# A change to a kernel

A Trainium2 kernel in raw Bass. Each change is traced through the code before it is run; then its result is given, and at the end why.

## The inputs

From the reference program:

~~~python
D_MODEL = 1024
BATCH = 1
SEQ = 128
DEPTH = 2
DEC_BATCH = 1
DEC_SEQ = 256
PAST_LEN = 128
GRID_W = 64
N_EVEN = (DEPTH + 1) // 2
N_ODD = DEPTH // 2
D_CONV = D_MODEL // 2
CONV_W = 3
MLA_HEADS = 8
NOPE_DIM = 64
ROPE_DIM = 32
V_DIM = (D_MODEL // 2) // MLA_HEADS
QK_DIM = NOPE_DIM + ROPE_DIM
Q_RANK = 3 * D_MODEL // 8
KV_RANK = D_MODEL // 4
AX_FREQS = ROPE_DIM // 4
ROPE_BASE = 10000.0
Q_BLOCK = 128
EV_SPLITS = [D_CONV, 2 * D_CONV, 3 * D_CONV, 3 * D_CONV + Q_RANK, 3 * D_CONV + Q_RANK + KV_RANK]
EV_IN = 3 * D_CONV + Q_RANK + KV_RANK + ROPE_DIM
EV_MIX = D_CONV + MLA_HEADS * V_DIM
CHUNK = 128
D_GM = D_MODEL
GM_GROUPS = 8
GM_CH = D_GM // GM_GROUPS
N_EXPERTS = 16
N_GROUPS = 4
EXP_PER_GROUP = N_EXPERTS // N_GROUPS
TOP_K = 2
D_EXPERT = D_MODEL // 4
EPS = 1e-6
kernel_name = "hybrid_flow_prefix_conv_mla_gmlp_moe"
_drawn_inputs = setup_inputs
def setup_inputs(seed: int = 0) -> dict:
    key = jax.random.key(seed)
    ks = iter(jax.random.split(key, 40))
    nrm = lambda shape, sc: jax.random.normal(next(ks), shape, jnp.float32) * sc
    D = D_MODEL
    return {
        "x_prompt": nrm((BATCH, SEQ, D), 1.0),
        "x_sample": nrm((DEC_BATCH, DEC_SEQ, D), 1.0),
        "cache_ckv": nrm((DEC_BATCH, N_EVEN, PAST_LEN, KV_RANK), 1.0),
        "cache_krope": nrm((DEC_BATCH, N_EVEN, PAST_LEN, ROPE_DIM), 1.0),
        "c": nrm((DEC_BATCH, D), 1.0),
        "c_ctx": nrm((D,), 1.0),
        "w_ada": nrm((DEPTH, D, 6 * D), 0.5 * D ** -0.5),
        "b_ada": nrm((DEPTH, 6 * D), 0.02),
        "g_mix": 1.0 + nrm((DEPTH, D), 0.02),
        "g_ffn": 1.0 + nrm((DEPTH, D), 0.02),
        "g_final": 1.0 + nrm((D,), 0.02),
        "ev_w_in": nrm((N_EVEN, D, EV_IN), D ** -0.5),
        "conv_w": nrm((N_EVEN, CONV_W, D_CONV), CONV_W ** -0.5),
        "q_norm_g": 1.0 + nrm((N_EVEN, Q_RANK), 0.02),
        "w_q_up": nrm((N_EVEN, Q_RANK, MLA_HEADS * QK_DIM), Q_RANK ** -0.5),
        "kv_norm_g": 1.0 + nrm((N_EVEN, KV_RANK), 0.02),
        "w_kv_up": nrm((N_EVEN, KV_RANK, MLA_HEADS * (NOPE_DIM + V_DIM)), KV_RANK ** -0.5),
        "ev_w_out": nrm((N_EVEN, EV_MIX, D), EV_MIX ** -0.5),
        "gm_w_in": nrm((N_ODD, D, 2 * D_GM), D ** -0.5),
        "gm_v_g": 1.0 + nrm((N_ODD, D_GM), 0.02),
        "gm_w_s": nrm((N_ODD, GM_GROUPS, CHUNK, CHUNK), CHUNK ** -0.5),
        "gm_b_s": 1.0 + nrm((N_ODD, GM_GROUPS, CHUNK), 0.02),
        "gm_w_out": nrm((N_ODD, D_GM, D), D_GM ** -0.5),
        "router_w": nrm((D, N_EXPERTS), D ** -0.5),
        "router_b": nrm((N_EXPERTS,), 0.01),
        "moe_w1": nrm((DEPTH, N_EXPERTS, D, D_EXPERT), D ** -0.5),
        "moe_w3": nrm((DEPTH, N_EXPERTS, D, D_EXPERT), D ** -0.5),
        "moe_w2": nrm((DEPTH, N_EXPERTS, D_EXPERT, D), D_EXPERT ** -0.5),
    }
def setup_inputs(seed=0):
    import zlib
    import numpy as np
    out = dict(_drawn_inputs(seed))
    spreads = {}
    factors = {'cache_krope': 3.249,
     'g_final': 2.916,
     'q_norm_g': 8.0,
     'kv_norm_g': 3.053,
     'gm_v_g': 2.997,
     'gm_b_s': 3.735}
    for name, (base, spread) in spreads.items():
        noise = np.random.default_rng([zlib.crc32(name.encode()), seed]).standard_normal(out[name].shape)
        drawn = base * np.exp(spread * noise) if base else spread * noise
        out[name] = __import__('jax').numpy.asarray(drawn.astype(out[name].dtype))
    for name, factor in factors.items():
        out[name] = (out[name] * factor).astype(out[name].dtype)
    return out
~~~

## The kernel

This version passes the check below. Parts that the changes do not touch are left out, as marked.

~~~python
from contextlib import ExitStack
import numpy as np
import concourse.bass as bass
from concourse import mybir
F32 = mybir.dt.float32
ALU = mybir.AluOpType
ACT = mybir.ActivationFunctionType
AX = mybir.AxisListType
P = 128
D = 1024
KD = D // P
TP, TS = 128, 256
T = TP + TS
NT = T // P
PAST = 128
NKEY = T + PAST
LAYERS = 2
HEADS, NOPE, ROPE, VD = 8, 64, 32, 64
QK = NOPE + ROPE
QR, KVR = 384, 256
NQ, NKV = QR // P, KVR // P
NE, NG, EPG = 16, 4, 4
# ... lines 23 to 29 left out
HALF_TILES = 3 * KD
EV_TILES = 18
# ... lines 32 to 37 left out
CHUNK_AT = {key: n for n, key in enumerate(CHUNKS)}
# ... lines 39 to 43 left out
    return [s + 1] if 2 <= s <= 6 else [], [s] if 3 <= s <= 7 else []
def dispatch_products(l):
    return ([("router", l), ("logits", l)] + [("h_row", l, t, c) for t in range(NT) for c in range(2)]
            + (ada_products([8], [9]) if l == 0 else []) + [("slots", l)])
# ... lines 48 to 55 stand in the diff
       + ([("probs_t", s - 1, 0), ("probs_t", s - 1, 1)] if 1 <= s <= HEADS else [])
       + ([("attend", s - 2)] if s >= 2 else [])]
    + [("mix_out", 0, d) for d in range(KD)] + [("norm", 1), ("ada_row", 8)]
# ... lines 59 to 62 left out
    + [("gm_u", j) for j in range(KD)] + [("spatial", g) for g in range(KD)]
    + [("mix_out", 1, d) for d in range(KD)] + [("norm", 3)] + dispatch_products(1)
    + [("ada_row", 15), ("ada_t", 15)]
# ... lines 66 to 71 stand in the diff
    return PRODUCT_AT[key] % BANKS, PRODUCT_AT[key] // BANKS
def takes(key):
    n = PRODUCT_AT[key]
    return sum(k[0] not in RESIDUALS + SCORES for k in PRODUCTS[n % BANKS:n + 1:BANKS])
def residuals(key):
    return sum(k[0] in RESIDUALS for k in PRODUCTS[:PRODUCT_AT[key] + 1])
def last_user(chunk):
    kind, i = chunk
    if kind == "ada":
        return ("ada_row", i)
# ... lines 82 to 88 stand in the diff
def build(nc, a, out):
    ctx = ExitStack()
    with ctx:
        def sb(name, shape):
            return ctx.enter_context(nc.sbuf_tensor(name, shape, F32))
        def sem(name):
            return ctx.enter_context(nc.semaphore(name))
        bank = [ctx.enter_context(nc.psum_tensor(f"bank{b}", [P, 512], F32)) for b in range(BANKS)]
        ring = sb("ring", [P, SLOTS, SLOT])
        xT = sb("xT", [P, KD, T])
        hT = sb("hT", [P, KD, T])
        qT = hT
# ... lines 101 to 124 stand in the diff
            n = int(np.prod(shape))
            view = work[:, at[0]:at[0] + n]
            at[0] += n
            if len(shape) == 2:
                view = view.rearrange("p (a b) -> p a b", b=shape[1])
            return view
        mixT = carve(KD, T)
        q_a = carve(NQ, T)
        ckvT = carve(NKV, NKEY)
        k_rope = carve(T)
        rope_t = carve(T)
        values = carve(NKEY // P, 512)
# ... lines 137 to 164 left out
            .rearrange("p (t n) -> p t n", n=D)
        zero = sb("zero", [P, D // 4])
        ada_row = sb("ada_row", [P, 2, 2 * P])
# ... lines 168 to 173 stand in the diff
        index = ctx.enter_context(nc.sbuf_tensor("index", [P, LAYERS, 2, NT], mybir.dt.uint32))
# ... lines 175 to 192 stand in the diff
        sm_max = sb("sm_max", [P, 2, 4])
        sm_neg = sb("sm_neg", [P, 2, 4])
        sm_sum = sb("sm_sum", [P, 2, 4])
        sm_inv = sb("sm_inv", [P, 2, 4])
        ring_full = [sem(f"ring_full{s}") for s in range(SLOTS)]
        full = [sem(f"bank_full{b}") for b in range(BANKS)]
        taken = [sem(f"bank_taken{b}") for b in range(BANKS)]
        s_c, s_consts, s_x, s_cache, s_odd = (sem(n) for n in ("c_in", "consts_in", "x_in", "cache_in", "odd_in"))
        s_zeroc, s_ones, s_csil = sem("silu_c_zeroed"), sem("constants_set"), sem("silu_c")
        s_mod = sem("mod_ready")
        s_sq, s_squ = sem("square_ready"), sem("square_used")
        s_norm, s_hs, s_hp = (sem(n) for n in ("norm_ready", "h_sample", "h_prompt"))
        s_qn, s_kn = sem("q_normed"), sem("kv_normed")
        s_qnope, s_qrope, s_krope, s_kropes = (sem(n) for n in ("q_nope", "q_rope", "k_rope_ready", "k_rope_spread"))
        s_even_key = sem("even_key")
        s_max, s_exp, s_prob = sem("neg_max"), sem("exp_done"), sem("probs_ready")
# ... lines 209 to 215 stand in the diff
        s_expert = layered("expert_done")
        s_we, s_dup, s_dsilu, s_dhid, s_dtr, s_dht, s_dn, s_dt = (layered(n) for n in (
            "all_weight", "all_up", "all_silu", "all_hidden", "all_hidden_t", "all_copied", "all_down", "all_summed"))
# ... lines 219 to 223 left out
        s_back = [[sem(f"y_gathered{l}_{t}") for t in range(NT)] for l in range(LAYERS)]
        s_h = [[sem(f"h_loaded{l}_{b}") for b in range(2)] for l in range(LAYERS)]
        s_yst = [[sem(f"y_stored{l}_{b}") for b in range(2)] for l in range(LAYERS)]
        s_chain = sem("vector_step")
        s_achain = sem("scalar_step")
        s_out = sem("stored")
        s_y = sem("y_ready")
# ... lines 231 to 244 left out
        def _(sp):
            def wait_used(n):
                kind, i = CHUNKS[n - SLOTS]
                if kind == "moe":
                    sp.wait_ge(s_expert[i[0]], i[1] + 1)
                else:
# ... lines 251 to 256 stand in the diff
                if kind == "moe" and i[1] == 2:
                    sp.wait_ge(s_sent, 2 * i[0] + 1)
                if (kind, i) == ("gm_in", 0):
                    sp.wait_ge(s_sent, 2)
# ... lines 261 to 263 left out
                sp.dma_start(ring[:, n % SLOTS, 0:src.shape[-1]], src).then_inc(ring_full[n % SLOTS], 16)
            def load_experts(l):
# ... lines 266 to 268 left out
                with sp.Fori(0, NE // SLOTS - 1) as i:
                    for j in range(SLOTS):
                        s = (base + j) % SLOTS
                        sp.wait_ge(s_expert[l], i * SLOTS + (j + 1))
                        sp.dma_start(ring[:, s, :], a["moe"][l, i * SLOTS + (SLOTS + j)]).then_inc(ring_full[s], 16)
            for l in range(LAYERS):
                first = 0 if l == 0 else CHUNK_AT[("moe", (0, NE - 1))] + 1
# ... lines 276 to 279 left out
        def _(pool):
            pool.memset(csil[:, :, :], 0.0).then_inc(s_zeroc, 1)
            for n, width in enumerate((D, QR, KVR)):
                pool.memset(share[:, n, :], 1.0 / width).then_inc(s_ones, 1)
            pool.memset(eps[:, :], EPS).then_inc(s_ones, 1)
            pool.memset(ones_b[:, :], 1.0).then_inc(s_ones, 1)
# ... lines 286 to 292 stand in the diff
            pool.wait_ge(s_zeroed, 16)
            def spread(l):
                for t in range(NT):
                    for c in range(2):
                        key = ("h_row", l, t, c)
                        pool.wait_ge(taken[bank_of(key)[0]], takes(key))
                    for c in range(2):
                        pool.indirect_dma_start(h_slots, bass.IndirectOffsetOnAxis(ap=index[:, l, c, t:t + 1], axis=0),
# ... lines 301 to 319 left out
            for l in range(LAYERS):
                pool.wait_ge(s_index, l + 1)
# ... lines 322 to 340 left out
        def _(act):
            chain = [0]
            def step(ins):
                ins.then_inc(s_achain, 1)
                chain[0] += 1
                act.wait_ge(s_achain, chain[0])
            def product(*key):
                b, turn = bank_of(key)
                act.wait_ge(full[b], turn + 1)
                return bank[b]
            def take(ins, *key):
# ... lines 352 to 362 stand in the diff
            act.activation(csil[:, :, 0:2], cvec[:], ACT.Silu).then_inc(s_csil, 1)
            def squares(q):
                for k in range(KD):
# ... lines 366 to 371 left out
                    act.activation(sq[:, k % 4, :], xT[:, k, :], ACT.Square).then_inc(s_sq, 1)
# ... lines 373 to 376 left out
            def modulate(q):
                act.wait_ge(s_mod, q + 1)
                for k in range(KD):
                    act.wait_ge(s_norm, q * KD + k + 1)
                    act.activation(hT[:, k, 0:TP], hT[:, k, 0:TP], ACT.Identity, bias=mod[:, q, k, 0:1],
                                   scale=gain1[:, q, k, 0:1]).then_inc(s_hp, 1)
            def ada(*chunks):
                for n in chunks:
                    if n >= 2:
                        product("ada_t", n - 2)
                    take(act.activation(ada_row[:, n % 2, :], product("ada_row", n)[:, 0:2 * P], ACT.Identity), "ada_row", n)
            squares(0)
# ... lines 389 to 395 stand in the diff
                wait_taken("ev_in", j)
                src = q_a[:, j, :] if j < NQ else ckvT[:, j - NQ, 0:T]
                if j == 4:
                    act.wait_ge(s_squ, squ_n[0] + 1)
                act.activation(sq[:, j % 4, :], src, ACT.Square).then_inc(s_sq, 1)
            squ_n[0] += NQ - 1 + NKV - 1
            root(q_rstd, "q_norm")
            root(rstd[:, :], "kv_norm")
            act.wait_ge(s_kn, NKV)
            act.dma_start(out["state_ckv"], ckvT[:, :, 0:TP]).then_inc(s_out, 16)
            act.wait_ge(s_krope, 1)
            act.dma_start(out["state_krope"], k_rope[NOPE:QK, 0:TP]).then_inc(s_out, 16)
# ... lines 408 to 413 stand in the diff
            wait_taken("ev_in", EV_TILES - 1)
            act.dma_start(kT[NOPE:QK, :, T:NKEY], a["cache_krope"]).then_inc(s_cache, 16)
            act.activation(kT[NOPE:QK, :, 0:T],
                           k_rope[NOPE:QK, :].rearrange("p (a t) -> p a t", a=1).to_broadcast([ROPE, HEADS, T]),
                           ACT.Identity).then_inc(s_kropes, 1)
# ... lines 419 to 426 stand in the diff
                if h >= 2:
                    product("probs_t", h - 2, 1)
                p0, p1 = product("score", h, 0), product("score", h, 1)
# ... lines 430 to 432 left out
            for s in range(HEADS + 3):
                if s < HEADS:
# ... lines 435 to 446 left out
            def experts_all(l):
                with act.Fori(0, NE // SLOTS) as i:
                    for n in range(SLOTS * NT):
# ... lines 450 to 453 left out
                        act.activation(hiddenT[:, b, :], bank[2 + b][:, 0:F], ACT.Identity).then_inc(s_dht[l], 1)
            def copy_h(l, i, e):
                b = e % 2
                act.wait_ge(s_turn0[l], i * SLOTS + (e + 1))
                act.activation(h_slotT[:, b, 0:512], bank[2][:, :], ACT.Identity).then_inc(s_copy0[l], 1)
# ... lines 459 to 461 left out
            def experts_routed(l):
# ... lines 463 to 465 left out
                def round_(i, static):
                    for j in range(SLOTS):
# ... lines 468 to 470 left out
                        act.activation(hiddenT[:, b, :], bank[6 + b][:, 0:F], ACT.Identity).then_inc(s_ht[l], 1)
# ... lines 472 to 477 left out
                        act.activation(y_slot[:, b, 0:512], bank[4][:, :], ACT.Identity).then_inc(s_y0[l], 1)
# ... lines 479 to 485 left out
                act.wait_ge(s_weight, 2 * l + 2)
                for t in range(NT):
                    act.wait_ge(s_back[l][t], 32)
                    act.activation(moe_out[:, t, :], moe_out[:, t, :], ACT.Identity, scale=weight[:, l, 0, t:t + 1])\
# ... lines 490 to 496 stand in the diff
                        key = ("h_row", l, t, c)
                        take(act.activation(h_rows[:, t, c * 512:c * 512 + 512], product(*key)[:, :], ACT.Identity), *key)
            def moe(l):
                act.wait_ge(s_index, l + 1)
                count = act.value_load(most_i[0:1, l:l + 1], min_val=0, max_val=T)
# ... lines 502 to 512 left out
            act.dma_start(v_gain, a["v_gain"].to_broadcast([P, D])).then_inc(s_odd, 16)
            act.dma_start(b_s, a["b_s"].to_broadcast([P, KD, P])).then_inc(s_odd, 16)
# ... lines 515 to 543 left out
            for k in range(KD):
                act.wait_ge(s_y, k + 1)
                act.dma_start(out["y"][:, k, :], hT[:, k, :]).then_inc(s_out, 16)
            act.wait_ge(s_out, 16 * (KD + 2))
        @block.vector
        def _(dve):
            chain = [0]
            def step(ins):
                ins.then_inc(s_chain, 1)
                chain[0] += 1
                dve.wait_ge(s_chain, chain[0])
            def product(*key):
                b, turn = bank_of(key)
                dve.wait_ge(full[b], turn + 1)
                return bank[b]
            def take(ins, *key):
                ins.then_inc(taken[bank_of(key)[0]], 1)
            def wait_taken(*key):
                dve.wait_ge(taken[bank_of(key)[0]], takes(key))
            def tt(o, x, y, op):
                return dve.tensor_tensor(o, x, y, op)
            def stt(o, x, s, y, op0, op1):
                return dve.scalar_tensor_tensor(out=o, in0=x, scalar=s, in1=y, op0=op0, op1=op1)
            def ada(*chunks):
                for n in chunks:
                    q, at_ = n // 4, n % 4 * ADA_TILES
                    four, two = (product("ada_t", n)[:, i * P:i * P + P].rearrange("p (g s) -> p g s", s=32)[:, :, 0:2]
# ... lines 571 to 576 left out
                    if n % 4 == 2:
                        g = gains[:, q, :].rearrange("p (n a) -> p n a", a=1).to_broadcast([P, KD, 2])
                        stt(gain1[:, q, :, :], mod[:, q, KD:2 * KD, :], 1.0, g, ALU.add, ALU.mult).then_inc(s_mod, 1)
                        dve.wait_ge(s_mod, q + 1)
            def inverse(rms, *key):
                wait_taken(*key)
                step(dve.reciprocal(rms, rms))
            def normalised(q, k):
                tt(hT[:, k, :], xT[:, k, :], rstd[:, :], ALU.mult).then_inc(s_norm, 1)
            def modulated(q, k):
                dve.wait_ge(s_norm, q * KD + k + 1)
                dve.tensor_scalar(hT[:, k, TP:T], hT[:, k, TP:T], gain1[:, q, k, 1:2], mod[:, q, k, 1:2],
                                  ALU.mult, ALU.add).then_inc(s_hs, 1)
            def norm(q):
                inverse(rstd[:, :], "norm", q)
# ... lines 592 to 598 stand in the diff
                else:
                    for k in range(KD):
                        normalised(q, k)
# ... lines 602 to 613 left out
                take(dve.tensor_copy(dst, product("ev_in", j)[:, 0:T]), "ev_in", j)
# ... lines 615 to 617 left out
            wait_taken("ev_in", 5)
            tt(k_rope[NOPE:QK, :], k_rope[NOPE:QK, :], rope_t[NOPE:QK, :], ALU.add).then_inc(s_krope, 1)
            inverse(q_rstd, "q_norm")
            for j in range(NQ):
                stt(q_a[:, j, :], q_a[:, j, :], qkv_g[:, j:j + 1], q_rstd, ALU.mult, ALU.mult).then_inc(s_qn, 1)
            inverse(rstd[:, :], "kv_norm")
            for j in range(NKV):
                stt(ckvT[:, j, 0:T], ckvT[:, j, 0:T], qkv_g[:, NQ + j:NQ + j + 1], rstd[:, :], ALU.mult,
                    ALU.mult).then_inc(s_kn, 1)
            dve.wait_ge(s_ones, 6)
            U = T + 4
            for j in range(4):
                wait_taken("ev_in", 6 + 2 * j)
# ... lines 631 to 633 left out
            for j in range(4):
                wait_taken("ev_in", 7 + 2 * j)
                if j > 0:
                    wait_taken("ev_in", 13 + j)
# ... lines 638 to 645 left out
            for h in range(HEADS):
# ... lines 647 to 653 left out
                tt(qT[NOPE:QK, h, :], qT[NOPE:QK, h, :], rope_t[NOPE:QK, :], ALU.add).then_inc(s_qrope, 1)
# ... lines 655 to 657 left out
                take(dve.tensor_copy(kT[0:NOPE, 2 * j + 1, :], ps[NOPE:P, :]), "k_up", j)
            def maxima(h):
# ... lines 660 to 664 left out
                dve.tensor_scalar(sm_neg[:, b, 0:3], sm_max[:, b, 0:3], -SCALE, None, ALU.mult).then_inc(s_max, 1)
# ... lines 666 to 672 left out
            for s in range(HEADS + 2):
# ... lines 674 to 677 left out
                if s >= 2:
                    h = s - 2
                    if h >= 2:
                        product("attend", h - 2)
                    take(dve.tensor_copy(probs_t[:, h % 2, 512:896], product("probs_t", h, 1)[:, 0:384]), "probs_t", h, 1)
                ada(*attention_ada(s)[1])
            def mix_out(l):
                for d in range(KD):
                    residual(l, 0, d, product("mix_out", l, d))
# ... lines 687 to 722 stand in the diff
                den = s_den[:, :].rearrange("p (t a) -> p t a", a=1).to_broadcast([P, NT, NE])
                tt(combine[:, :, :], sc3, den, ALU.mult).then_inc(s_comb, 1)
# ... lines 725 to 748 stand in the diff
                dve.memset(moe_out, 0.0).then_inc(s_dt[l], 1)
                dve.wait_ge(s_dt[l], 1)
                with dve.Fori(0, NE // SLOTS) as i:
                    for j in range(SLOTS):
# ... lines 753 to 756 left out
                        for t in range(NT):
# ... lines 758 to 760 left out
                            stt(hidden[:, b, :], silu[:, b, :], weight_e[:, j, t:t + 1], bank[b][:, F:2 * F],
                                ALU.mult, ALU.mult).then_inc(s_dhid[l], 1)
# ... lines 763 to 774 left out
            def gate(l, i, e):
                dve.wait_ge(s_silu[l], i * SLOTS + (e + 1))
                tt(hidden[:, e % 2, :], silu[:, e % 2, :], bank[e % 2][:, F:2 * F], ALU.mult).then_inc(s_hid[l], 1)
            def experts_routed(l):
# ... lines 779 to 794 left out
                for t in range(NT):
                    dve.wait_ge(s_scaled[l], t + 1)
                    stt(moe_out[:, t, :], second[:, t, :], weight[:, l, 1, t:t + 1], moe_out[:, t, :],
                        ALU.mult, ALU.add).then_inc(s_sum[l], 1)
# ... lines 799 to 824 left out
            for t in range(NT):
                stt(v_rows[:, t, :], v_rows[:, t, :], ss[:, 3 + t:4 + t], v_gain, ALU.mult, ALU.mult).then_inc(s_vn, 1)
            for g in range(KD):
# ... lines 828 to 832 left out
                tt(mixT[:, g, :], sg_t[:, g % 2, :], uT[:, g, :], ALU.mult).then_inc(s_sg, 1)
                dve.wait_ge(s_sg, g + 1)
# ... lines 835 to 841 left out
            for k in range(KD):
                stt(hT[:, k, :], xT[:, k, :], gains[:, 4, k:k + 1], rstd[:, :], ALU.mult, ALU.mult).then_inc(s_y, 1)
        @block.tensor
        def _(pe):
            def opened(*key):
                n = PRODUCT_AT[key]
                if n >= BANKS:
                    emptied(PRODUCTS[n - BANKS])
                return bank[n % BANKS]
            def emptied(key):
                if key[0] in RESIDUALS:
                    pe.wait_ge(s_res, residuals(key))
                elif key[0] in SCORES:
                    pe.wait_ge(s_exp, 3 * key[1] + 2 + key[2])
                else:
                    pe.wait_ge(taken[bank_of(key)[0]], takes(key))
            def closed(ins, *key):
                ins.then_inc(full[bank_of(key)[0]], 1)
            def weights(chunk, columns):
                n = CHUNK_AT[chunk]
                pe.wait_ge(ring_full[n % SLOTS], 16 * (n // SLOTS + 1))
                return ring[:, n % SLOTS, 0:KD * columns].rearrange("p (k n) -> p k n", n=columns)
# ... lines 864 to 889 left out
            def mean_squares(key, tiles, n):
# ... lines 891 to 898 left out
                closed(mm, *key)
            sq_at = [0]
            def norm(q):
                sq_at[0] = 0
                mean_squares(("norm", q), KD, 0)
# ... lines 904 to 914 stand in the diff
            norm(0)
# ... lines 916 to 925 stand in the diff
            mean_squares(("q_norm",), NQ, 1)
            mean_squares(("kv_norm",), NKV, 2)
            for n in range(6, EV_TILES):
                ev_in(n)
            n = CHUNK_AT[("qkv", 0)]
# ... lines 931 to 954 stand in the diff
                    pe.wait_ge(s_kropes, 1)
                if h % 2 == 0:
                    pe.wait_ge(s_even_key, h // 2 + 1)
                else:
                    emptied(("k_up", h // 2))
                ps = opened("score", h, 0)
                pe.matmul(ps[:, 0:P], qT[0:QK, h, 0:TP], kT[0:QK, h, 0:TP], start=True, stop=True)
                mm = pe.matmul(ps[:, P:512], qT[0:QK, h, TP:TP + P], kT[0:QK, h, TP:NKEY], start=True, stop=True)
                closed(mm, "score", h, 0)
                ps = opened("score", h, 1)
                mm = pe.matmul(ps[:, 0:384], qT[0:QK, h, TP + P:T], kT[0:QK, h, TP:NKEY], start=True, stop=True)
                closed(mm, "score", h, 1)
            def turn(h):
# ... lines 968 to 975 left out
            def attend(h):
# ... lines 977 to 984 left out
                for kt in range(3):
                    mm = pe.matmul(ps[0:VD, TP:T], values[:, 1 + kt, h * VD:h * VD + VD],
                                   pt[:, P + kt * TS:P + (kt + 1) * TS], start=(kt == 0), stop=(kt == 2))
                closed(mm, "attend", h)
            for s in range(HEADS + 2):
                if s < HEADS:
                    score(s)
                ada(attention_ada(s)[1], attention_ada(s)[0])
                if 1 <= s <= HEADS:
# ... lines 994 to 1005 stand in the diff
                for k in range(KD):
                    g = k % 4
                    normed(2 * l + 1, k)
                    mm = pe.matmul(ps[32 * g:32 * g + 32, 0:T], router_w[:, k, :], hT[:, k, :], start=(k < 4), stop=(k >= 4))
                closed(mm, "router", l)
                emptied(("router", l))
                ps = opened("logits", l)
# ... lines 1013 to 1023 left out
                pe.wait_ge(s_mask, l + 1)
                pe.wait_ge(s_prefix, 1)
# ... lines 1026 to 1033 left out
            def experts_all(l):
                chunk = CHUNK_AT[("moe", (l, 0))]
                with pe.Fori(0, NE // SLOTS) as i:
                    def up(n, tiles):
                        j, t = n // NT, n % NT
                        s, turn = (chunk + j) % SLOTS, (chunk + j) // SLOTS
                        if t == 0 and 0 in tiles:
                            pe.wait_ge(ring_full[s], i * 16 + 16 * (turn + 1))
# ... lines 1042 to 1076 left out
            def experts_routed(l):
# ... lines 1078 to 1089 left out
                def up(i, e, tiles):
                    s, turn = (chunk + e) % SLOTS, (chunk + e) // SLOTS
                    if 0 in tiles:
                        pe.wait_ge(ring_full[s], i * 16 + 16 * (turn + 1))
# ... lines 1094 to 1125 left out
            def moe(l):
# ... lines 1127 to 1129 left out
                pe.wait_ge(s_index, l + 1)
# ... lines 1131 to 1157 left out
            for c in range(2):
                w = weights(("gm_in", c), 512)
                for t in range(NT):
                    ps = opened("gm_v", t, c)
                    for k in range(KD):
                        if c == 0 and t == 0:
                            normed(2, k)
                        mm = pe.matmul(ps[:, :], hT[:, k, t * P:t * P + P], w[:, k, :], start=(k == 0), stop=(k == KD - 1))
                    closed(mm, "gm_v", t, c)
            for j in range(KD):
                transposed(("gm_u", j), weights(("gm_in", 2 + j // 4), 512), j % 4, hT)
            pe.wait_ge(s_vn, NT)
            pe.wait_ge(s_odd, 48)
            for g in range(KD):
                ps = opened("spatial", g)
# ... lines 1173 to 1179 stand in the diff
            ada_rows(15)
            ada_turned(15)
# ... lines 1182 to 1188 stand in the diff
def rope_swap(w):
    return w.reshape(*w.shape[:-1], 2, 2, ROPE // 4)[..., ::-1, :].reshape(w.shape)
def laid_out(x_prompt, x_sample, cache_ckv, cache_krope, c, c_ctx, w_ada, b_ada, g_mix, g_ffn, g_final,
             ev_w_in, conv_w, q_norm_g, w_q_up, kv_norm_g, w_kv_up, ev_w_out,
             gm_w_in, gm_v_g, gm_w_s, gm_b_s, gm_w_out, router_w, router_b, moe_w1, moe_w3, moe_w2):
    o = {}
    o["xT"] = tiles_first(np.concatenate([x_prompt[0], x_sample[0]]).T)
    o["cvec"] = tiles_first(np.stack([c_ctx, c[0]], 1))
    cols = lambda v: v.reshape(-1, P).T
    o["b_ada"] = np.stack([cols(b_ada[l, h * 3 * D:(h + 1) * 3 * D]) for l in range(LAYERS) for h in range(2)], 1)
    o["gains"] = np.stack([cols(g) for g in (g_mix[0], g_ffn[0], g_mix[1], g_ffn[1], g_final)], 1)
# ... lines 1200 to 1206 stand in the diff
    freq = 10000.0 ** (-np.arange(ROPE // 4, dtype=np.float32) / np.float32(ROPE // 4))
    ang = np.stack([(pos // 64)[:, None] * freq, (pos % 64)[:, None] * freq], 1).astype(np.float32)
    cos = np.repeat(np.cos(ang)[:, :, None, :], 2, 2).reshape(TS, ROPE).T
    sin = (np.sin(ang)[:, :, None, :] * np.array([-1.0, 1.0])[None, None, :, None]).reshape(TS, ROPE).T
    rope = np.zeros((P, T), np.float32)
    rope[NOPE:QK, :TP] = 1.0
    rope[NOPE:QK, TP:] = cos
    rope[QK:P, TP:] = sin
# ... lines 1215 to 1220 stand in the diff
    o["b_s"] = gm_b_s[0][None]
    o["w_sT"] = gm_w_s[0].transpose(2, 0, 1)
    chunked = lambda w, n: np.stack([tiles_first(w[:, i:i + n]).reshape(P, -1) for i in range(0, w.shape[1], n)])
    o["ada_w"] = np.stack([chunked(w_ada[l][:, h * 3 * D:(h + 1) * 3 * D], ADA_COLS)
                           for l in range(LAYERS) for h in range(2)])
    b, cg, v, qa, kva, kr = np.split(ev_w_in[0], [512, 1024, 1536, 1920, 2176], axis=1)
    cv = np.stack([cg.reshape(D, 4, P), v.reshape(D, 4, P)], 2).reshape(D, 1024)
    o["ev_in"] = chunked(np.concatenate([qa, kva, np.zeros((D, NOPE), np.float32), kr, rope_swap(kr), cv, b], 1), 768)
# ... lines 1229 to 1257 left out
~~~

## The check

Each version is built for the chip and then run in the instruction-level simulator with its race detector on. The run must end, and the outputs must be finite and agree with the reference within bounds. A version can fail by a data race, a semaphore race, a deadlock, NaN or inf, wrong values, a read of memory that it has not written, or a refusal by the build. The simulator fills memory that was never written with NaN and refuses most reads of bytes that still belong to an earlier tile.

## Change 1, to the kernel above

~~~diff
--- before.py
+++ after.py
@@ -48,8 +48,8 @@
 PRODUCTS = (
     [("norm", 0), ("ada_row", 0), ("ada_row", 1)] + ada_products([0, 1, 2], [2]) + [("ev_in", n) for n in range(6)]
     + [("q_norm",), ("kv_norm",)] + [("ev_in", n) for n in range(6, EV_TILES)]
+    + [("v_up", t) for t in range(NKEY // P)]
     + [("q_up", h) for h in range(HEADS)] + [("k_up", j) for j in range(HEADS // 2)]
-    + [("v_up", t) for t in range(NKEY // P)]
     + [key for s in range(HEADS + 2)
        for key in ([("score", s, 0), ("score", s, 1)] if s < HEADS else [])
        + [("ada_row", n) for n in attention_ada(s)[0]] + [("ada_t", n) for n in attention_ada(s)[1]]
@@ -66,6 +66,9 @@
     + [("moe_t", 1, d) for d in range(KD)] + [("norm", 4)])
 PRODUCT_AT = {key: n for n, key in enumerate(PRODUCTS)}
 BANKS = 8
+SMALLS = (("b_ada", (LAYERS * 2, HALF_TILES)), ("gains", (5, KD)), ("conv_w", (4, 3)), ("qkv_g", (NQ + NKV,)), ("rope", (T,)),
+          ("ident", (P,)), ("router_w", (KD, 32)), ("router_b", (NE,)), ("threshold", (EPG * EPG,)),
+          ("expert_base", (NT * NE,)), ("earlier", (P,)))
 RESIDUALS = ("mix_out", "moe_t")
 SCORES = ("score",)
 def bank_of(key):
@@ -82,7 +85,7 @@
     if kind == "ev_in":
         return ("ev_in", 6 * i + 5)
     if kind == "qkv":
-        return ("v_up", NKEY // P - 1)
+        return ("k_up", HEADS // 2 - 1)
     if kind == "gm_in":
         return ("gm_v", NT - 1, i) if i < 2 else ("gm_u", 4 * (i - 2) + 3)
     return ("mix_out", 0 if kind == "ev_out" else 1, 4 * i + 3)
@@ -101,24 +104,24 @@
         sq = sb("sq", [P, 4, T])
         rstd = sb("rstd", [P, T])
         logit_t = sb("logit_t", [P, T])
+        smalls = sb("smalls", [P, sum(int(np.prod(shape)) for _, shape in SMALLS)])
+        small, n = {}, 0
+        for name, shape in SMALLS:
+            size = int(np.prod(shape))
+            view = smalls[:, n:n + size]
+            small[name] = view.rearrange("p (a b) -> p a b", b=shape[1]) if len(shape) == 2 else view
+            n += size
+        (b_ada, gains, conv_w, qkv_g, rope, ident, router_w, router_b, threshold, expert_base, earlier) = (
+            small[name] for name, _ in SMALLS)
         cvec = sb("cvec", [P, KD, 2])
         csil = sb("csil", [P, KD, 32])
         ones_b = ctx.enter_context(nc.sbuf_tensor("ones_b", [P, P], mybir.dt.bfloat16))
         earlier_b = ctx.enter_context(nc.sbuf_tensor("earlier_b", [P, P], mybir.dt.bfloat16))
         top_b = ctx.enter_context(nc.sbuf_tensor("top_b", [P, NT * NE], mybir.dt.bfloat16))
-        b_ada = sb("b_ada_sb", [P, LAYERS * 2, HALF_TILES])
-        gains = sb("gains_sb", [P, 5, KD])
         mod = sb("mod", [P, LAYERS * 2, HALF_TILES, 2])
         gain1 = sb("gain1", [P, LAYERS * 2, KD, 2])
-        conv_w = sb("conv_w_sb", [P, 4, 3])
-        qkv_g = sb("qkv_g_sb", [P, NQ + NKV])
-        rope = sb("rope_sb", [P, T])
-        ident = sb("ident_sb", [P, P])
         eps = sb("eps", [P, 1])
         share = sb("share", [P, 3, P])
-        router_w = sb("router_w_sb", [P, KD, 32])
-        router_b = sb("router_b_sb", [P, NE])
-        before = sb("before_sb", [P, EPG * EPG])
         work = sb("work", [P, 15744])
         at = [0]
         def carve(*shape):
@@ -168,6 +171,7 @@
         ss = sb("ss", [P, 8])
         s_slot = sb("s_slot", [P, NT * NE])
         s_tmp = sb("s_tmp", [P, NT * NE])
+        s_last = sb("s_last", [P, NT * NE])
         s_eq = sb("s_eq", [P, NT * NE])
         s_first = sb("s_first", [P, 2, NT])
         weight = sb("weight", [P, LAYERS, 2, NT])
@@ -175,18 +179,14 @@
         most = sb("most", [P, 1])
         scrap = sb("scrap", [1, 1])
         most_i = ctx.enter_context(nc.sbuf_tensor("most_i", [P, LAYERS], mybir.dt.int32))
-        expert_base = sb("expert_base_sb", [P, NT * NE])
-        earlier = sb("earlier_sb", [P, P])
         h_slots = nc.dram_tensor("h_slots", [NE * P, D], F32).ap()
         y_slots = nc.dram_tensor("y_slots", [NE * P, D], F32).ap()
         s_score = sb("s_score", [P, NT * NE])
         s_sel = sb("s_sel", [P, NT * NE])
         s_gt = sb("s_gt", [P, NT * NE, EPG])
-        s_ge = sb("s_ge", [P, NT * NE, EPG])
         s_top = sb("s_top", [P, NT * NE])
         s_g = sb("s_g", [P, NT * NG])
         s_ggt = sb("s_ggt", [P, NT * NG, NG])
-        s_gge = sb("s_gge", [P, NT * NG, NG])
         s_den = sb("s_den", [P, NT])
         s_g4 = sb("s_g4", [P, NT * NG])
         combine = sb("combine", [P, NT, NE])
@@ -209,7 +209,7 @@
         s_res = sem("residual")
         s_vss, s_vrms, s_vn, s_sg = sem("v_squares"), sem("v_rms"), sem("v_normed"), sem("spatial_gated")
         s_sent = sem("rows_sent")
-        s_prefix, s_logit, s_rexp, s_weight = sem("prefix_ready"), sem("logits_summed"), sem("router_exp"), sem("weight_ready")
+        s_prefix, s_rexp, s_weight = sem("prefix_ready"), sem("router_exp"), sem("weight_ready")
         s_comb, s_mask, s_index, s_zeroed = sem("combine_ready"), sem("mask_ready"), sem("index_ready"), sem("slots_zeroed")
         def layered(name):
             return [sem(f"{name}{l}") for l in range(LAYERS)]
@@ -251,6 +251,7 @@
                     b, turn = bank_of(last_user((kind, i)))
                     sp.wait_ge(full[b], turn + 1)
             sp.dma_start(cvec[:], a["cvec"]).then_inc(s_c, 16)
+            sp.dma_start(smalls[:], a["smalls"]).then_inc(s_consts, 16)
             sp.dma_start(xT[:], a["xT"]).then_inc(s_x, 16)
             def load(n):
                 kind, i = CHUNKS[n]
@@ -286,7 +287,7 @@
             pool.memset(u_pad, 0.0).then_inc(s_ones, 1)
             pool.memset(zero[:, :], 0.0).then_inc(s_ones, 1)
             pool.wait_ge(s_ones, 7)
-            b, turn = bank_of(("v_up", NKEY // P - 1))
+            b, turn = bank_of(("q_norm",))
             pool.wait_ge(full[b], turn + 1)
             pool.dma_start(h_slots.rearrange("(p e) (c d) -> p (e c) d", p=P, c=4),
                            zero[:, :].rearrange("p (a d) -> p a d", a=1).to_broadcast([P, NE * 4, D // 4])).then_inc(s_zeroed, 16)
@@ -352,11 +353,6 @@
                 ins.then_inc(taken[bank_of(key)[0]], 1)
             def wait_taken(*key):
                 act.wait_ge(taken[bank_of(key)[0]], takes(key))
-            smalls = [(b_ada, "b_ada"), (gains, "gains"), (conv_w, "conv_w"), (qkv_g, "qkv_g"), (rope, "rope"),
-                      (ident, "ident"), (router_w, "router_w"), (router_b, "router_b"), (before, "before"),
-                      (expert_base, "expert_base"), (earlier, "earlier")]
-            for tile, name in smalls:
-                act.dma_start(tile[:], a[name]).then_inc(s_consts, 16)
             act.dma_start(ckvT[:, :, T:NKEY], a["cache_ckv"]).then_inc(s_cache, 16)
             act.wait_ge(s_c, 16)
             act.wait_ge(s_zeroc, 1)
@@ -389,7 +385,7 @@
             act.wait_ge(s_ones, 4)
             root(rstd[:, :], "norm", 0)
             ada(0, 1, 2)
-            act.wait_ge(s_consts, 16 * len(smalls))
+            act.wait_ge(s_consts, 16)
             act.activation(earlier_b[:, :], earlier[:, :], ACT.Identity).then_inc(s_prefix, 1)
             modulate(0)
             for j in range(NQ + NKV):
@@ -408,6 +404,8 @@
             for j in range(4):
                 n = 6 + 2 * j
                 take(act.activation(c_gate[:, j, :], product("ev_in", n)[:, 0:T], ACT.Identity), "ev_in", n)
+            for t in range(NKEY // P):
+                take(act.activation(values[:, t, :], product("v_up", t)[:, :], ACT.Identity), "v_up", t)
             for h in range(HEADS):
                 ps = product("q_up", h)
                 act.activation(qT[0:NOPE, h, :], ps[0:NOPE, 0:T], ACT.Identity).then_inc(s_qnope, 1)
@@ -419,8 +417,6 @@
             for j in range(HEADS // 2):
                 ps = product("k_up", j)
                 act.activation(kT[0:NOPE, 2 * j, :], ps[0:NOPE, :], ACT.Identity).then_inc(s_even_key, 1)
-            for t in range(NKEY // P):
-                take(act.activation(values[:, t, :], product("v_up", t)[:, :], ACT.Identity), "v_up", t)
             def exps(h):
                 b = h % 2
                 act.wait_ge(s_max, h + 1)
@@ -490,7 +486,7 @@
                         .then_inc(s_scaled[l], 1)
             def dispatch(l):
                 take(act.activation(logit_t[:, :], product("router", l)[:, 0:T], ACT.Identity), "router", l)
-                act.wait_ge(s_logit, l + 1)
+                wait_taken("logits", l)
                 act.activation(s_score[:, :], s_score[:, :], ACT.Exp, scale=-1.0).then_inc(s_rexp, 1)
                 for t in range(NT):
                     for c in range(2):
@@ -592,7 +588,7 @@
                 if q == 0:
                     for k in range(KD):
                         normalised(q, k)
-                    dve.wait_ge(s_consts, 16 * 11)
+                    dve.wait_ge(s_consts, 16)
                     ada(0, 1, 2)
                     for k in range(KD):
                         modulated(q, k)
@@ -687,36 +683,30 @@
             def route(l):
                 ps = product("logits", l)[:, 0:T].rearrange("p (t g e) -> p t e g", g=4, e=32)[:, :, 0:NE, :]
                 take(dve.tensor_reduce(s_score[:, :].rearrange("p (t e) -> p t e", e=NE), ps, AX.X, ALU.add), "logits", l)
-                wait_taken("logits", l)
-                dve.tensor_scalar(s_sel[:, :], s_score[:, :], 1.0, None, ALU.mult).then_inc(s_logit, 1)
                 dve.wait_ge(s_rexp, l + 1)
                 step(dve.tensor_scalar(s_score[:, :], s_score[:, :], 1.0, None, ALU.add))
                 step(dve.reciprocal(s_score[:, :], s_score[:, :]))
                 sc3 = s_score[:, :].rearrange("p (t e) -> p t e", e=NE)
-                rb = router_b[:, :].rearrange("p (a e) -> p a e", a=1).to_broadcast([P, NT, NE])
+                rb = router_b.rearrange("p (a e) -> p a e", a=1).to_broadcast([P, NT, NE])
                 step(tt(s_sel[:, :].rearrange("p (t e) -> p t e", e=NE), sc3, rb, ALU.add))
-                def ranks(score, groups, gt, ge, rank):
+                def ranks(score, groups, gt, rank):
                     other = score.rearrange("p (g a j) -> p g a j", a=1, j=4).to_broadcast([P, groups, 4, 4])
                     own = score.rearrange("p (g i a) -> p g i a", i=4, a=1).to_broadcast([P, groups, 4, 4])
                     gt4 = gt[:].rearrange("p (g i) j -> p g i j", i=4)
-                    ge4 = ge[:].rearrange("p (g i) j -> p g i j", i=4)
-                    first = before[:, :].rearrange("p (a i j) -> p a i j", a=1, j=4).to_broadcast([P, groups, 4, 4])
-                    tt(gt4, other, own, ALU.is_gt)
-                    step(tt(ge4, other, own, ALU.is_equal))
-                    step(tt(ge4, ge4, first, ALU.mult))
-                    step(tt(gt4, gt4, ge4, ALU.add))
+                    least = threshold.rearrange("p (a i j) -> p a i j", a=1, j=4).to_broadcast([P, groups, 4, 4])
+                    step(tt(gt4, other, own, ALU.subtract))
+                    step(tt(gt4, gt4, least, ALU.is_ge))
                     step(dve.tensor_reduce(rank, gt[:], AX.X, ALU.add))
-                ranks(s_sel[:, :], NT * NG, s_gt, s_ge, s_top[:, :])
-                step(dve.tensor_scalar(s_top[:, :], s_top[:, :], 2.0, None, ALU.is_lt))
-                step(tt(s_sel[:, :], s_sel[:, :], s_top[:, :], ALU.mult))
+                ranks(s_sel[:, :], NT * NG, s_gt, s_top[:, :])
+                step(stt(s_sel[:, :], s_top[:, :], 2.0, s_sel[:, :], ALU.is_lt, ALU.mult))
+                dve.tensor_scalar(s_top[:, :], s_top[:, :], 2.0, None, ALU.is_lt)
                 step(dve.tensor_reduce(s_g[:, :], s_sel[:, :].rearrange("p (g j) -> p g j", j=4), AX.X, ALU.add))
-                ranks(s_g[:, :], NT, s_ggt, s_gge, s_g4[:, :])
-                step(dve.tensor_scalar(s_g4[:, :], s_g4[:, :], 1.0, None, ALU.is_lt))
-                top3 = s_top[:, :].rearrange("p (g j) -> p g j", j=4)
+                ranks(s_g[:, :], NT, s_ggt, s_g4[:, :])
+                four = lambda x: x[:, :].rearrange("p (g j) -> p g j", j=4)
                 best = s_g4[:, :].rearrange("p (g a) -> p g a", a=1).to_broadcast([P, NT * NG, 4])
-                step(tt(top3, top3, best, ALU.mult))
-                dve.tensor_copy(top_b[:, :], s_top[:, :]).then_inc(s_mask, 1)
+                stt(four(top_b), best, 1.0, four(s_top), ALU.is_lt, ALU.mult).then_inc(s_mask, 1)
                 dve.wait_ge(s_mask, l + 1)
+                step(stt(four(s_top), best, 1.0, four(s_top), ALU.is_lt, ALU.mult))
                 step(tt(s_score[:, :], s_score[:, :], s_top[:, :], ALU.mult))
                 step(dve.tensor_reduce(s_den[:, :], sc3, AX.X, ALU.add))
                 step(dve.reciprocal(s_den[:, :], s_den[:, :]))
@@ -725,24 +715,25 @@
                 dve.wait_ge(s_comb, l + 1)
             def place(l):
                 ps = product("slots", l)
-                step(dve.reduce_max(most[:, 0:1], ps[:, NT * NE:NT * NE + NE], AX.X))
-                dve.tensor_copy(most_i[:, l:l + 1], most[:, 0:1])
-                take(tt(s_slot[:, :], ps[:, 0:NT * NE], expert_base[:, :], ALU.add), "slots", l)
+                dve.reduce_max(most[:, 0:1], ps[:, NT * NE:NT * NE + NE], AX.X)
+                take(tt(s_slot[:, :], ps[:, 0:NT * NE], expert_base, ALU.add), "slots", l)
                 wait_taken("slots", l)
                 three = lambda x: x[:, :].rearrange("p (t e) -> p t e", e=NE)
                 spread = lambda x: x.rearrange("p (t a) -> p t a", a=1).to_broadcast([P, NT, NE])
-                step(stt(s_tmp[:, :], s_top[:, :], -4096.0, s_slot[:, :], ALU.mult, ALU.add))
-                step(dve.tensor_reduce(s_first[:, 0, :], three(s_tmp), AX.X, ALU.min))
+                dve.tensor_copy(most_i[:, l:l + 1], most[:, 0:1])
+                stt(s_tmp[:, :], s_top[:, :], -4096.0, s_slot[:, :], ALU.mult, ALU.add)
+                step(tt(s_last[:, :], s_top[:, :], s_slot[:, :], ALU.mult))
+                dve.tensor_reduce(s_first[:, 0, :], three(s_tmp), AX.X, ALU.min)
+                step(dve.tensor_reduce(s_first[:, 1, :], three(s_last), AX.X, ALU.max))
+                dve.tensor_scalar(index[:, l, 0, :], s_first[:, 0, :], 4096.0, None, ALU.add)
+                dve.tensor_copy(index[:, l, 1, :], s_first[:, 1, :]).then_inc(s_index, 1)
+                dve.wait_ge(s_index, l + 1)
                 step(dve.tensor_scalar(s_first[:, 0, :], s_first[:, 0, :], 4096.0, None, ALU.add))
-                step(tt(s_tmp[:, :], s_top[:, :], s_slot[:, :], ALU.mult))
-                step(dve.tensor_reduce(s_first[:, 1, :], three(s_tmp), AX.X, ALU.max))
-                dve.tensor_copy(index[:, l, :, :], s_first[:, :, :]).then_inc(s_index, 1)
                 for c in range(2):
                     step(tt(three(s_eq), three(s_slot), spread(s_first[:, c, :]), ALU.is_equal))
                     step(tt(three(s_eq), three(s_eq), combine[:, :, :], ALU.mult))
                     dve.tensor_reduce(weight[:, l, c, :], three(s_eq), AX.X, ALU.add).then_inc(s_weight, 1)
                     dve.wait_ge(s_weight, 2 * l + c + 1)
-                dve.wait_ge(s_index, l + 1)
             def experts_all(l):
                 for t, c in [(t, c) for t in range(NT) for c in range(2)]:
                     wait_taken("h_row", l, t, c)
@@ -904,11 +895,11 @@
             def normed(q, k):
                 pe.wait_ge(s_hs, q * KD + k + 1)
                 pe.wait_ge(s_hp, q * KD + k + 1)
-            def transposed(key, w, j, x, q=None):
+            def transposed(key, w, j, x, ready=None):
                 ps = opened(*key)
                 for k in range(KD):
-                    if q is not None:
-                        normed(q, k)
+                    if ready is not None:
+                        ready(k)
                     mm = pe.matmul(ps[:, 0:T], w[:, k, j * P:j * P + P], x[:, k, :], start=(k == 0), stop=(k == KD - 1))
                 closed(mm, *key)
             pe.wait_ge(s_ones, 4)
@@ -916,10 +907,11 @@
             pe.wait_ge(s_csil, 1)
             ada_rows(0)
             ada_rows(1)
-            pe.wait_ge(s_consts, 16 * 11)
+            pe.wait_ge(s_consts, 16)
             ada([0, 1, 2], [2])
             def ev_in(n):
-                transposed(("ev_in", n), weights(("ev_in", n // 6), 768), n % 6, hT, 0 if n == 0 else None)
+                transposed(("ev_in", n), weights(("ev_in", n // 6), 768), n % 6, hT,
+                           (lambda k: normed(0, k)) if n == 0 else None)
             for n in range(6):
                 ev_in(n)
             sq_at[0] = 0
@@ -931,24 +923,24 @@
             pe.wait_ge(ring_full[n % SLOTS], 16 * (n // SLOTS + 1))
             w_q = ring[:, n % SLOTS, 0:NQ * HEADS * P].rearrange("p (k n) -> p k n", k=NQ)
             w_kv = ring[:, n % SLOTS, NQ * HEADS * P:NQ * HEADS * P + NKV * 1024].rearrange("p (k n) -> p k n", k=NKV)
+            pe.wait_ge(s_kn, NKV)
+            pe.wait_ge(s_cache, 32)
+            for t in range(NKEY // P):
+                ps = opened("v_up", t)
+                for k in range(NKV):
+                    mm = pe.matmul(ps[:, :], ckvT[:, k, t * P:t * P + P], w_kv[:, k, 512:1024], start=(k == 0), stop=(k == NKV - 1))
+                closed(mm, "v_up", t)
             pe.wait_ge(s_qn, NQ)
             for h in range(HEADS):
                 ps = opened("q_up", h)
                 for k in range(NQ):
                     mm = pe.matmul(ps[:, 0:T], w_q[:, k, h * P:h * P + P], q_a[:, k, :], start=(k == 0), stop=(k == NQ - 1))
                 closed(mm, "q_up", h)
-            pe.wait_ge(s_kn, NKV)
-            pe.wait_ge(s_cache, 32)
             for j in range(HEADS // 2):
                 ps = opened("k_up", j)
                 for k in range(NKV):
                     mm = pe.matmul(ps[:, :], w_kv[:, k, j * P:j * P + P], ckvT[:, k, :], start=(k == 0), stop=(k == NKV - 1))
                 closed(mm, "k_up", j)
-            for t in range(NKEY // P):
-                ps = opened("v_up", t)
-                for k in range(NKV):
-                    mm = pe.matmul(ps[:, :], ckvT[:, k, t * P:t * P + P], w_kv[:, k, 512:1024], start=(k == 0), stop=(k == NKV - 1))
-                closed(mm, "v_up", t)
             def score(h):
                 pe.wait_ge(s_qrope, h + 1)
                 if h == 0:
@@ -994,12 +986,18 @@
                     turn(s - 1)
                 if s >= 2:
                     attend(s - 2)
+            def mixed(l):
+                def even(k):
+                    if k < 4:
+                        emptied(("ev_in", 14 + k))
+                    else:
+                        emptied(("attend", 2 * k - 8))
+                        emptied(("attend", 2 * k - 7))
+                return even if l == 0 else lambda k: pe.wait_ge(s_sg, k + 1)
             def mix_out(l):
                 for d in range(KD):
-                    transposed(("mix_out", l, d), weights(("ev_out" if l == 0 else "gm_out", d // 4), 512), d % 4, mixT)
-            emptied(("ev_in", EV_TILES - 1))
-            for h in range(HEADS):
-                emptied(("attend", h))
+                    transposed(("mix_out", l, d), weights(("ev_out" if l == 0 else "gm_out", d // 4), 512), d % 4, mixT,
+                               mixed(l) if d == 0 else None)
             mix_out(0)
             def dispatch(l):
                 ps = opened("router", l)
@@ -1173,7 +1171,6 @@
                 for t in range(NT):
                     mm = pe.matmul(ps[:, t * P:t * P + P], v_rows[:, t, g * P:g * P + P], w_sT[:, g, :], start=True, stop=True)
                 closed(mm, "spatial", g)
-            pe.wait_ge(s_sg, KD)
             mix_out(1)
             norm(3)
             dispatch(1)
@@ -1182,7 +1179,7 @@
             moe(1)
             moe_add(1)
             norm(4)
-_LOADED = ("cvec", "xT", "b_ada", "gains", "conv_w", "qkv_g", "rope", "ident", "router_w", "router_b", "before", "expert_base", "earlier",
+_LOADED = ("cvec", "xT", "smalls",
            "cache_ckv", "cache_krope", "v_gain", "b_s", "w_sT", "ada_w", "ev_in", "qkv", "ev_out", "gm_in", "gm_out", "moe")
 def tiles_first(w):
     return w.reshape(w.shape[0] // P, P, -1).transpose(1, 0, 2)
@@ -1200,7 +1197,8 @@
     o["conv_w"] = conv_w[0].T.reshape(4, P, 3).transpose(1, 0, 2)
     o["qkv_g"] = np.concatenate([cols(q_norm_g[0]), cols(kv_norm_g[0])], 1)
     o["ident"] = np.eye(P, dtype=np.float32)
-    o["before"] = np.broadcast_to(np.tril(np.ones((EPG, EPG), np.float32), -1).reshape(1, -1), (P, EPG * EPG))
+    tiny = np.finfo(np.float32).tiny
+    o["threshold"] = np.broadcast_to(np.triu(np.full((EPG, EPG), tiny, np.float32)).reshape(1, -1), (P, EPG * EPG))
     o["expert_base"] = np.broadcast_to(np.tile(np.arange(NE, dtype=np.float32) * P, NT)[None], (P, NT * NE))
     o["earlier"] = np.triu(np.ones((P, P), np.float32), 1)
     pos = np.arange(TS)
@@ -1215,6 +1213,7 @@
     o["rope"] = rope
     o["router_w"] = tiles_first(np.concatenate([router_w, np.zeros((D, 32 - NE), np.float32)], 1))
     o["router_b"] = np.broadcast_to(router_b[None], (P, NE))
+    o["smalls"] = np.concatenate([np.reshape(o[name], (P, -1)) for name, _ in SMALLS], 1)
     o["cache_ckv"] = tiles_first(cache_ckv[0, 0].T)
     o["cache_krope"] = np.broadcast_to(cache_krope[0, 0].T[:, None, :], (ROPE, HEADS, PAST))
     o["v_gain"] = gm_v_g[0][None]
~~~

### Trace

1. The diff, hunk by hunk.
- `PRODUCTS`: the four `v_up` entries move ahead of `q_up` and `k_up`, which alters the PSUM bank and turn of all 16 products.
- `SMALLS`: eleven constant tiles become views of one tile `smalls`, and `before` becomes `threshold`.
- `last_user`: the `qkv` chunk now ends at the last `k_up`.
- SBUF: `s_last` is added; `s_ge` and `s_gge` go. `s_logit` goes.
- SP: one DMA of `smalls` increments `s_consts` by 16, and the ACT loop of eleven DMAs goes. The waits in ACT, DVE and PE become 16.
- Pool: the zeroing DMA waits on `q_norm` instead of the last `v_up`.
- ACT: the `v_up` copies move from after `k_up` to before `q_up`. `dispatch` waits on `taken` of `logits`.
- DVE: `ranks`, the top-2 masks and `place` are rewritten.
- PE: `transposed` takes a callable, the `v_up` matmuls and the waits on `s_kn` and `s_cache` move ahead of `q_up`, and `mix_out` waits per k tile.
- Host: `threshold` and `o["smalls"]` are added.

2. Is the packed constant tile consistent? The sizes are 96+40+12+5+384+128+256+16+16+48+128 = 1129 floats. `np.reshape(o[name], (P, -1))` concatenates in `SMALLS` order, the order in which the views are cut. Every listed `o[...]` is set above the `o["smalls"]` line. All offsets are multiples of 4 bytes, which is the element alignment that fp32 needs. One DMA adds 16, and the printed waits on `s_consts` ask for 16. Closed.

3. Does the new rank test give the same order? `threshold[i, j]` is `tiny` for j >= i and 0 for j < i, with i the own index and j the other. For j < i, `other - own >= 0` counts ties, as the old `before` term did. For j = i, 0 >= tiny is false. For j > i, a strictly greater value is needed. Differences of scores near sigmoid size are far above `tiny` unless they are exactly zero. Each of the three instructions is stepped before the next reads its result. Closed.

4. Are the masks ordered? `step(stt(s_sel, s_top, 2.0, ...))` ends before `s_top` is overwritten in place. That overwrite has no increment of its own, but several stepped DVE instructions follow before `four(s_top)` is read, and the Trainium skill describes the VectorE queue as strict FIFO. `top_b` is written with 0 or 1, `s_mask` is waited for, and only then is `s_top` multiplied by the group mask. Closed.

5. In `place`, can `most` be stale when `most_i` copies it? `reduce_max` has no increment, but the `tt` to `s_slot` behind it on the same engine increments `taken`, and `wait_taken("slots", l)` stands before `tensor_copy(most_i...)`. The two index writes are followed by `dve.wait_ge(s_index, l + 1)`, and only then does `s_first` gain 4096 in place. `most_i` is written before the instruction that increments `s_index`. Closed.

6. Does dropping `s_logit` leave `s_score` open? The DVE reduce writes `s_score` and increments `taken` of the `logits` bank. ACT does `wait_taken("logits", l)`, then the Exp, then increments `s_rexp`; DVE waits on `s_rexp` before touching `s_score`. The next product on that bank is opened only after `emptied`, so no other increment can meet the wait early. Closed.

7. Bank turns after the reordering. The total stays 4+8+4 = 16, so indices from the first `score` on are unchanged. `v_up` 0 to 3 replace `ev_in` 10 to 13; `q_up` 0 to 3 replace `ev_in` 14 to 17, and `q_up` 4 to 7 replace `v_up` 0 to 3; `k_up` replaces `q_up` 0 to 3. `opened` waits for each of these through `emptied`. The first four `score` products now replace `q_up` 4 to 7. The tables rebuild `takes` from the list, so the counts follow.

8. `s_cache` is now waited for earlier on PE. The new order is:
`pe.wait_ge(s_kn, NKV)`, `pe.wait_ge(s_cache, 32)`, then `v_up` 0 to 3, then `pe.wait_ge(s_qn, NQ)`, `q_up`, `k_up`.
Who increments `s_cache`? Both printed increments are DMAs issued by ACT. The first is `act.dma_start(ckvT[:, :, T:NKEY], a["cache_ckv"]).then_inc(s_cache, 16)`, near the start. The second is `act.dma_start(kT[NOPE:QK, :, T:NKEY], a["cache_krope"]).then_inc(s_cache, 16)`. So 32 means both caches have landed.

9. Where does ACT issue the second one? In the new ACT stream the order after `out["state_krope"]` is:
- the `c_gate` loop over `ev_in` 6, 8, 10, 12;
- `for t in range(NKEY // P): take(act.activation(values[:, t, :], product("v_up", t)[:, :], ...))`;
- the `q_up` loop;
- `wait_taken("ev_in", EV_TILES - 1)`;
- the `cache_krope` DMA;
- `k_rope` spreading and the `k_up` loop.
For t = 0, `product("v_up", 0)` emits `act.wait_ge(full[b], turn + 1)`. That count arrives only with `closed(mm, "v_up", 0)` on PE.

10. Can PE close `v_up` 0 first? Its matmuls stand behind `pe.wait_ge(s_cache, 32)`. At that moment `s_cache` holds 16, from `cache_ckv` alone. The other 16 needs ACT to pass `v_up` 0 to 3, and after them `q_up` 0 to 7, which PE also issues behind the same wait. ACT waits for PE, and PE waits for ACT. A wait holds back the later instructions in its own engine's stream, and the Trainium skill's overview says that each engine runs its own instruction stream and synchronises only through semaphores. Both engines stop.

11. Was the cycle absent before? Earlier, PE ran all eight `q_up` groups ahead of `s_cache`. ACT copied them, issued the `cache_krope` DMA and only later reached `v_up`, after `k_up`. With ACT's `v_up` copies now ahead of that DMA and PE's wait now ahead of `q_up`, as it already was of `v_up`, the order is reversed on both sides. Could a left-out line supply the missing 16? The semaphore is named `cache_in`, two cache arrays are loaded, and 32 equals exactly those two DMAs. A third increment would have let the earlier wait of 32 pass with one cache still unread.

12. Remaining places, briefly. `mixed(0)` waits for `ev_in` 14 to 17 and for the `attend` pairs 0,1 to 6,7 with k = 4 to 7, matching two heads of 64 rows per tile. `mixed(1)` waits on `s_sg` per k. The `q_norm` wait in Pool meets an earlier product that closes. None of these is reached before the stop in step 10.

13. Weighing. The masks, ranks, constants and bank turns close. The cycle between `pe.wait_ge(s_cache, 32)` and `product("v_up", 0)` on ACT does not depend on timing, since ACT's in-order stream holds the second cache DMA behind it on every schedule. The forecast is a deadlock in layer 0, after the `ev_in` products and before the first `v_up` product closes.

Verdict before the run: it deadlocks (chance of passing: 3 in 100).

### Result

The version deadlocked.

~~~text
DeadlockException: Deadlock detected!
simulate(): machine quiescent with 21 timeline(s) still parked — deadlock:
  core 0 I-1691: parked on SemWait { wait: SyncWait { sync_type: semaphore, id: 111, ant_name: Some("bank_full7"), wait_mode: sem_ge_imm, wait_value: Some(4), wait_reg: None }, receive_overhead_ns: 7 }
  core 0 I-244: parked on SemWait { wait: SyncWait { sync_type: semaphore, id: 155, ant_name: Some("index_ready"), wait_mode: sem_ge_imm, wait_value: Some(1), wait_reg: None }, receive_overhead_ns: 8 }
  core 0 I-3351: parked on SemWait { wait: SyncWait { sync_type: semaphore, id: 123, ant_name: Some("cache_in"), wait_mode: sem_ge_imm, wait_value: Some(32), wait_reg: None }, receive_overhead_ns: 12 }
  core 0 I-562: parked on SemWait { wait: SyncWait { sync_type: semaphore, id: 107, ant_name: Some("bank_full3"), wait_mode: sem_ge_imm, wait_value: Some(4), wait_reg: None }, receive_overhead_ns: 8 }
[cut]
~~~

## Trying a fix

Step 10 found it. The PE timeline waits for `cache_in` 32, which needs the second cache DMA. The wait for `bank_full3` 4 is likely ACT at `v_up` 0, and `bank_full7` 4 likely DVE at `q_up` 0. The printed message is cut.

~~~diff
--- before.py
+++ after.py
@@ -925,5 +925,5 @@
             w_kv = ring[:, n % SLOTS, NQ * HEADS * P:NQ * HEADS * P + NKV * 1024].rearrange("p (k n) -> p k n", k=NKV)
             pe.wait_ge(s_kn, NKV)
-            pe.wait_ge(s_cache, 32)
+            pe.wait_ge(s_cache, 16)
             for t in range(NKEY // P):
                 ps = opened("v_up", t)
@@ -937,4 +937,5 @@
                     mm = pe.matmul(ps[:, 0:T], w_q[:, k, h * P:h * P + P], q_a[:, k, :], start=(k == 0), stop=(k == NQ - 1))
                 closed(mm, "q_up", h)
+            pe.wait_ge(s_cache, 32)
             for j in range(HEADS // 2):
                 ps = opened("k_up", j)
~~~

`v_up` needs only `cache_ckv`, the first 16. The `cache_krope` DMA is issued after ACT sees `v_up` close, so its increments are ordered after the wait for 16. The wait for 32 before `k_up` still covers every `score`, and ACT reaches that DMA without `k_up`. The remaining risk is a hidden overlap of `values`, now written earlier, or a fault in the rewritten routing; both look small. Chance of passing: 87 in 100.

The patched version passed the check.

The pass confirms that PE gets past `v_up` with a wait of 16 and that the wait of 32 is met before `k_up`; the patched version was not run on a chip. The patch cures the fault and keeps the reordering. `k_up` reads only `ckvT` of the cached data, so the wait of 32 in front of it orders more than the data need; beside `s_kropes` in `score` it would also do. The owners of the `bank_full` waits rest on left-out lines.

## Why change 1 failed

The deciding rule, from the code and from the separate in-order streams that the Trainium skill's overview describes: a wait must not need an increment that can be issued only after a result of the instructions that the wait holds back. Before the change, ACT's `cache_krope` DMA stood ahead of its `v_up` copies and needed no product from behind PE's wait, which protected these lines. A chip would hang too (not run).

The trace in hindsight. Steps 8 to 10 decided it. Step 12 is false where it says "None of these is reached before the stop". Pool's `q_norm` wait is among those places, and PE closes `q_norm` before any `v_up`, so that wait is reached and met earlier; the finding does not depend on it. Step 1 is false where it says that the turn of all 16 products alters: every one changes its bank, but `q_up` only moves four places later in the list, so four of its eight products keep their turn. The 1129 floats and the bank replacements in step 7 recount correctly. Step 11 partly leaned on the semaphore's name to exclude a hidden increment; the park at 32 settles that doubt. The closings in steps 3 to 6 were not tested by the failing run, which stopped earlier; the patched version keeps those lines and passes.

To carry over. When products and their copies move together on two engines, check each wait that moved along: every increment it counts must stand, in the stream that issues it, ahead of the first instruction that needs, directly or through another engine, a result from behind that wait. A count covering two DMAs needs both issue points traced.
